# A change to a kernel

A Trainium2 kernel in Tile for eight cores. Each change is traced through the code before it is run; then its result is given, and at the end why.

## The inputs

From the reference program:

~~~python
D_MODEL = 1024
BATCH = 1
SEQ = 1024
DEPTH = 1
N_META = 16
MIX_WIDTH = D_MODEL
MIX_A = MIX_WIDTH // 2
MIX_B = MIX_WIDTH - MIX_A
N_POOL_GROUPS = 4
POOL_GROUP_DIM = MIX_A // N_POOL_GROUPS
POOL_WINDOWS = (2, 4, 8, 16)
N_CONV_HEADS = 8
CONV_WIDTH = 3
MIX_IN = MIX_A + 3 * MIX_B
N_PEER_HEADS = 8
N_KEYS = 128
N_EXPERTS = N_KEYS * N_KEYS
D_QUERY = 256
D_QUERY_HALF = D_QUERY // 2
PEER_TOPK = 16
TOKEN_BLOCK = 128
EPS = 1e-6
kernel_name = "hymba_pool_shortconv_peer_layer"
_drawn_inputs = setup_float32
def setup_float32(seed: int = 0) -> dict:
    key = jax.random.key(0)
    ks = jax.random.split(key, 16)
    f32 = jnp.float32
    nrm = lambda k, shape, scale: jax.random.normal(k, shape, f32) * scale
    gain = lambda k, shape: 1.0 + 0.02 * jax.random.normal(k, shape, f32)
    return {
        "x": jax.random.normal(ks[0], (BATCH, SEQ, D_MODEL), f32),
        "meta_tokens": nrm(ks[1], (N_META, D_MODEL), 1.0),
        "norm_mix_g": gain(ks[2], (DEPTH, D_MODEL)),
        "w_in": nrm(ks[3], (DEPTH, D_MODEL, MIX_IN), D_MODEL ** -0.5),
        "pool_w": nrm(ks[4], (DEPTH, N_POOL_GROUPS, POOL_GROUP_DIM, POOL_GROUP_DIM), POOL_GROUP_DIM ** -0.5),
        "pool_scale": 1.0 + 0.1 * jax.random.normal(ks[5], (DEPTH, MIX_A), f32),
        "conv_w": nrm(ks[6], (DEPTH, CONV_WIDTH, MIX_B), CONV_WIDTH ** -0.5),
        "norm_a_g": gain(ks[7], (DEPTH, MIX_A)),
        "norm_b_g": gain(ks[8], (DEPTH, MIX_B)),
        "w_out": nrm(ks[9], (DEPTH, MIX_WIDTH, D_MODEL), MIX_WIDTH ** -0.5),
        "norm_ffn_g": gain(ks[10], (DEPTH, D_MODEL)),
        "w_query": nrm(ks[11], (DEPTH, D_MODEL, N_PEER_HEADS * D_QUERY), D_MODEL ** -0.5),
        "sub_keys": nrm(ks[12], (DEPTH, N_PEER_HEADS, 2, N_KEYS, D_QUERY_HALF), D_QUERY_HALF ** -0.5),
        "expert_u": nrm(ks[13], (DEPTH, N_EXPERTS, D_MODEL), D_MODEL ** -0.5),
        "expert_v": nrm(ks[14], (DEPTH, N_EXPERTS, D_MODEL), 0.5),
        "norm_final_g": gain(ks[15], (D_MODEL,)),
    }
def setup_float32(seed=0):
    import zlib
    import numpy as np
    out = dict(_drawn_inputs(seed))
    spreads = {}
    factors = {'meta_tokens': 2.734,
     'norm_a_g': 30.076,
     'norm_b_g': 31.472,
     'norm_final_g': 23.553,
     'norm_ffn_g': 16.868}
    for name, (base, spread) in spreads.items():
        noise = np.random.default_rng([zlib.crc32(name.encode()), seed]).standard_normal(out[name].shape)
        drawn = base * np.exp(spread * noise) if base else spread * noise
        out[name] = __import__('jax').numpy.asarray(drawn.astype(out[name].dtype))
    for name, factor in factors.items():
        out[name] = (out[name] * factor).astype(out[name].dtype)
    return out
def setup_inputs():
    return {k: jnp.asarray(v).astype(jnp.bfloat16) for k, v in setup_float32(0).items()}
~~~

## The kernel

This version passes the check below. Parts that the changes do not touch are left out, as marked.

~~~python
from concourse import mybir
import concourse.bass as bass
from concourse.masks import make_identity
AF = mybir.ActivationFunctionType
OP = mybir.AluOpType
BF = mybir.dt.bfloat16
F32 = mybir.dt.float32
I32 = mybir.dt.int32
U32 = mybir.dt.uint32
GROUPS = [list(range(8))]
FGROUPS = [(0, 1, 2, 3, 4), (5,), (6,), (7,)]
EPS = 1e-6
G0 = 21
def input_shard_spec():
    a = ("core_a", "core_b", "hbm")
    return {"expert_u": (None, a, None), "expert_v": (None, a, None)}
def kernel(tc, ins, outs):
    nc = tc.nc
    out = outs[0]
    with tc.sbuf_pool(name="cst", bufs=1) as cst, \
         tc.sbuf_pool(name="big", bufs=1) as big, \
         tc.psum_pool(name="ps", bufs=2) as psp:
        def acc_tile(shape, name):
            return psp.tile(shape, F32, name=name, tag="acc", bufs=4)
        def tr_tile(shape, name, dt=BF):
            return psp.tile(shape, dt, name=name, tag="tr", bufs=2)
        def g_tile(shape, name, dt=F32):
            return psp.tile(shape, dt, name=name, tag="gg", bufs=2)
        ENG = mybir.EngineType
        chc = cst.tile([128, 32], F32, name="chc")
        gfc = cst.tile([128, 16], F32, name="gfc")
        xfT = cst.tile([128, 4, 8, 32], BF, name="xfT")
        gT = cst.tile([128, 3, 128], BF, name="gT")
        skT = cst.tile([128, 16, 128], BF, name="skT")
        ident = cst.tile([128, 128], BF, name="ident")
        identf = cst.tile([128, 128], F32, name="identf")
        onesb = cst.tile([128, 128], BF, name="onesb")
        mhalf = cst.tile([128, 1], F32, name="mhalf")
        epsc = cst.tile([128, 1], F32, name="epsc")
        warm = cst.tile([128, 1], F32, name="warm")
        iotaC = cst.tile([128, 128, 8], BF, name="iotaC")
        Z = cst.tile([128, 128], BF, name="Z")
        xT = big.tile([128, 8192], BF, name="xT", tag="xT")
        PIECES = [(0, 1), (1, 2), (2, 4)]
        xTp = [xT[:, 2048 * a:2048 * b].rearrange("p (r f) -> p r f", r=8) for a, b in PIECES]
        uv = ins["expert_u"][0].rearrange("(a p) d -> p a d", p=128)
        UN = {}
        UT = {}
        def load_u(a2):
            UN[a2] = cst.tile([128, 2, 1024], BF, name="un%d" % a2, tag="un", bufs=4)
            nc.sync.dma_start(out=UN[a2][:], in_=uv[:, 2 * a2:2 * a2 + 2, :])
        def load_ut(a2, engs):
            for i in range(2):
                a = 2 * a2 + i
                pu = tr_tile([128, 8, 128], "pu")
                for k in range(8):
                    nc.tensor.transpose(pu[:, k, :], UN[a2][:, i, k * 128:(k + 1) * 128], ident[:])
                ut = big.tile([128, 8, 128], BF, name="ut%d" % a, tag="ut", bufs=16)
                if engs[i] == "v":
                    nc.vector.tensor_copy(out=ut[:], in_=pu[:])
                else:
                    nc.scalar.copy(out=ut[:], in_=pu[:])
                UT[a] = ut
        with tc.sbuf_pool(name="fr", bufs=1, reuse_waits="tile") as fr:
            win = big.tile([128, 8, 2048], BF, name="win", tag="b1")
            wiv = ins["w_in"][0].rearrange("(k p) n -> p k n", p=128)
            CH = [0, 1, 4, 6, 5, 7, 2, 3]
            def load_win(q):
                nc.sync.dma_start(out=win[:, :, q * 256:(q + 1) * 256], in_=wiv[:, :, q * 256:(q + 1) * 256])
            rows = fr.tile([32, 128], BF, name="rows")
            rows2 = fr.tile([8, 128], BF, name="rows2")
            hm = fr.tile([32, 1024], BF, name="hm")
            pidu = fr.tile([32, 1], U32, name="pidu")
            nc.scalar.dma_start(out=pidu[:], in_=nc.partition_id_tensor[0:1, 0:1].partition_broadcast(32).rearrange("a b c -> a (b c)"))
            nc.scalar.dma_start(out=rows2[:], in_=ins["norm_mix_g"][0].rearrange("(a p) -> a p", p=128))
            nc.scalar.dma_start(out=hm[16:32, :], in_=ins["meta_tokens"][:, :])
            pid = nc.sync.partition_id()
            xin = ins["x"][0]
            xo = fr.tile([128, 1024], BF, name="xo")
            nc.sync.dma_start(out=xo[:], in_=xin[bass.ds(pid * 128, 128), :])
            nc.sync.dma_start(out=hm[0:16, :], in_=xin[bass.ds(((pid + 7) % 8) * 128 + 112, 16), :])
            for q in CH[0:2]:
                load_win(q)
            poolw = fr.tile([128, 4, 128], BF, name="poolw")
            nc.sync.dma_start(out=poolw[:], in_=ins["pool_w"][0].rearrange("g c d -> c g d"))
            for q in CH[2:]:
                load_win(q)
            wout = big.tile([128, 8, 1024], BF, name="wout", tag="b3")
            wov = ins["w_out"][0].rearrange("(k p) n -> p k n", p=128)
            for q in range(4):
                nc.sync.dma_start(out=wout[:, :, 256 * q:256 * q + 256], in_=wov[:, :, 256 * q:256 * q + 256])
            load_u(0)
            load_u(1)
            skn = cst.tile([128, 16, 128], BF, name="skn", tag="un", bufs=4)
# ... lines 95 to 97 left out
            with tc.manual_schedule(engines={ENG.PE, ENG.DVE, ENG.Activation, ENG.Pool}):
# ... lines 99 to 102 left out
                ri = fr.tile([32, 1], I32, name="ri")
# ... lines 104 to 110 left out
                pf = fr.tile([32, 4], F32, name="pf")
                sel = fr.tile([32, 16], BF, name="sel")
                fold = fr.tile([32, 16], BF, name="fold")
# ... lines 114 to 120 left out
                sqx = fr.tile([128, 8, 144], BF, name="sqx")
                xgT = fr.tile([128, 8, 144], BF, name="xgT")
                xrT = fr.tile([128, 8, 128], BF, name="xrT")
# ... lines 124 to 137 left out
                def xg(b):
                    nc.vector.tensor_tensor(out=xgT[:, 4 * b:4 * b + 4, 16:144], in0=pts[b][:], in1=gmb[:, 4 * b:4 * b + 4, :].to_broadcast([128, 4, 128]), op=OP.mult)
                def xs(b):
                    nc.scalar.activation(out=sqx[:, 4 * b:4 * b + 4, 16:144], in_=pts[b][:], func=AF.Square)
# ... lines 142 to 147 left out
                PJ = {}
                def proj(q):
                    ps = acc_tile([128, 2, 144], "pj%d" % q)
                    for i in range(2):
                        ct = 2 * q + i
                        for k in range(8):
                            nc.tensor.matmul(ps[:, i, :], lhsT=win[:, k, ct * 128:(ct + 1) * 128], rhs=xgT[:, k, :], start=(k == 0), stop=(k == 7))
                    PJ[q] = ps
# ... lines 156 to 158 left out
                rt = fr.tile([128, 144], F32, name="rt")
                rB = fr.tile([128, 144], F32, name="rB")
                rB2 = fr.tile([128, 144], F32, name="rB2")
# ... lines 162 to 166 left out
                f2 = big.tile([128, 8192], F32, name="f2", tag="b2")
# ... lines 168 to 173 left out
                cv = fr.tile([128, 4, 128], F32, name="cv")
                yb = fr.tile([128, 4, 128], F32, name="yb")
                pooled = fr.tile([128, 4, 128], BF, name="pooled")
                yT = fr.tile([128, 8, 128], BF, name="yT")
                sq = fr.tile([128, 8, 128], BF, name="sq")
                sd = fr.tile([128, 2, 128], F32, name="sd")
                rn = fr.tile([128, 2, 128], F32, name="rn")
                PN = {}
                r2 = rB[:].unsqueeze(1).to_broadcast([128, 2, 144])
                r22 = rB2[:].unsqueeze(1).to_broadcast([128, 2, 144])
                CUR = {}
                def a_in(q):
                    nc.vector.tensor_tensor(out=acopy[:, 2 * q:2 * q + 2, :], in0=PJ[q][:], in1=r2, op=OP.mult)
                def a_win(g, eng):
                    cur = acopy[:, g, :]
                    for lv in range(g + 1):
                        sh = 1 << lv
                        lo = 2 * sh - 1
                        nx = fr.tile([128, 144], F32, name="pl", tag="pl%d" % (g == 3), bufs=2)
                        eng.tensor_tensor(out=nx[:, lo:144], in0=cur[:, lo:144], in1=cur[:, lo - sh:144 - sh], op=OP.add)
                        cur = nx
                    CUR[g] = cur
                def a_out(g):
                    nc.vector.scalar_tensor_tensor(out=pooled[:, g, :], in0=CUR[g][:, 16:144], scalar=1.0 / (2 << g), in1=acopy[:, g, 16:144], op0=OP.mult, op1=OP.subtract)
                def a_mix(g):
                    nc.tensor.matmul(py[:, g, :], lhsT=poolw[:, g, :], rhs=pooled[:, g, :], start=True, stop=True)
                def a_sq(g):
                    nc.scalar.activation(out=sq[:, g, :], in_=py[:, g, :], func=AF.Square, scale=chc[:, g:g + 1])
                    nc.scalar.activation(out=ysa[:, g, :], in_=py[:, g, :], func=AF.Copy, scale=gfc[:, 8 + g:9 + g])
                def c_in(i):
                    nc.vector.tensor_tensor(out=ccopy[:, 2 * i:2 * i + 2, :], in0=PJ[4 + i][:], in1=r22, op=OP.mult)
                def v_in(i):
                    nc.vector.tensor_tensor(out=u[:, 2 * i:2 * i + 2, :], in0=PJ[6 + i][:], in1=ccopy[:, 2 * i:2 * i + 2, :], op=OP.mult)
                    for g in (2 * i, 2 * i + 1):
                        nc.scalar.activation(out=cv[:, g, :], in_=u[:, g, 14:142], func=AF.Copy, scale=chc[:, 12 + g:13 + g])
                def taps(i):
                    for tap in (1, 2):
                        for g in (2 * i, 2 * i + 1):
                            nc.vector.scalar_tensor_tensor(out=cv[:, g, :], in0=u[:, g, 14 + tap:142 + tap], scalar=chc[:, 12 + 4 * tap + g:13 + 4 * tap + g], in1=cv[:, g, :], op0=OP.mult, op1=OP.add)
                    (nc.gpsimd, nc.vector)[i].tensor_tensor(out=cv[:, 2 * i:2 * i + 2, :], in0=cv[:, 2 * i:2 * i + 2, :], in1=rB[:, 16:144].unsqueeze(1).to_broadcast([128, 2, 128]), op=OP.mult)
                def b_in(i):
                    sl = slice(2 * i, 2 * i + 2)
                    nc.vector.tensor_tensor(out=yb[:, sl, :], in0=PJ[2 + i][:, :, 16:144], in1=cv[:, sl, :], op=OP.mult)
                    nc.scalar.activation(out=sq[:, 4 + 2 * i:6 + 2 * i, :], in_=yb[:, sl, :], func=AF.Square)
                    nc.gpsimd.tensor_tensor(out=yT[:, 4 + 2 * i:6 + 2 * i, :], in0=yb[:, sl, :], in1=chc[:, 8 + 2 * i:10 + 2 * i].unsqueeze(2).to_broadcast([128, 2, 128]), op=OP.mult)
                def nrm_mm(br, ks):
                    if br not in PN:
                        PN[br] = tr_tile([128, 128], "pn%d" % br, F32)
                    for k in ks:
                        nc.tensor.matmul(PN[br][:], lhsT=onesb[:], rhs=sq[:, 4 * br + k, :], start=(k == 0), stop=(k == 3))
                def nrm(br):
                    nc.scalar.activation(out=sd[:, br, :], in_=PN[br][:], func=AF.Sqrt, scale=1.0 / 512.0, bias=epsc[:])
# ... lines 226 to 236 left out
                py = g_tile([128, 4, 128], "py")
# ... lines 238 to 268 left out
                def out_mm(q, br):
                    if q == 3:
                        po[(3, br)] = tr_tile([128, 2, 128], "po3%d" % br, F32)
                    elif (q // 2, br) not in po:
                        po[(q // 2, br)] = acc_tile([128, 4, 128], "po%d%d" % (q // 2, br))
                    pt_, o4 = (po[(3, br)], 6) if q == 3 else (po[(q // 2, br)], 4 * (q // 2))
                    for i in range(2):
                        dt = 2 * q + i
                        for k in range(4):
                            nc.tensor.matmul(pt_[:, dt - o4, :], lhsT=wout[:, 4 * br + k, dt * 128:(dt + 1) * 128], rhs=yT[:, 4 * br + k, :], start=(k == 0), stop=(k == 3 and br == 1))
                        if br == 0:
                            nc.tensor.matmul(pt_[:, dt - o4, :], lhsT=ident[:], rhs=xrT[:, dt, :], start=False, stop=True)
                sqh = fr.tile([128, 8, 128], BF, name="sqh")
                pnf = g_tile([128, 128], "pnf")
                rb4 = rn[:, 1, :].unsqueeze(1).to_broadcast([128, 2, 128])
                def h_b(q):
                    sl = slice(2 * q, 2 * q + 2)
                    ps_ = slice(0, 2) if q == 3 else slice(2 * (q % 2), 2 * (q % 2) + 2)
                    pk_ = 3 if q == 3 else q // 2
                    nc.vector.tensor_tensor(out=hT[:, sl, :], in0=po[(pk_, 1)][:, ps_, :], in1=rb4, op=OP.mult)
                    nc.vector.tensor_tensor(out=hT[:, sl, :], in0=hT[:, sl, :], in1=po[(pk_, 0)][:, ps_, :], op=OP.add)
                    nc.scalar.activation(out=sqh[:, sl, :], in_=hT[:, sl, :], func=AF.Square)
                    nc.gpsimd.tensor_tensor(out=hg[:, sl, :], in0=hT[:, sl, :], in1=chc[:, 24 + 2 * q:26 + 2 * q].unsqueeze(2).to_broadcast([128, 2, 128]), op=OP.mult)
                def h_n(q):
                    for i in range(2):
                        nc.tensor.matmul(pnf[:], lhsT=onesb[:], rhs=sqh[:, 2 * q + i, :], start=(q == 0 and i == 0), stop=(q == 3 and i == 1))
                out_mm(0, 0)
                nrm_mm(1, (0, 1))
# ... lines 297 to 310 left out
                sdf = fr.tile([128, 128], F32, name="sdf")
                rF = fr.tile([128, 128], F32, name="rF")
                nc.scalar.activation(out=sdf[:], in_=pnf[:], func=AF.Sqrt, scale=1.0 / 1024.0, bias=epsc[:])
                load_ut(0, "aa")
                for qa, qb in PIECES:
                    ts = slice(32 * qa, 32 * qb)
                    nc.vector.reciprocal(out=rF[:, ts], in_=sdf[:, ts])
                    for q in range(qa, qb):
                        tq = slice(32 * q, 32 * q + 32)
                        nc.vector.tensor_tensor(out=xfT[:, q], in0=hg[:, :, tq], in1=rF[:, tq].unsqueeze(1).to_broadcast([128, 8, 32]), op=OP.mult)
                with tc.collective(replica_groups=GROUPS, shared_outs=[xT[:]], sems=3, stream="ag") as cc:
                    for i, (qa, qb) in enumerate(PIECES):
                        cc.remote_dma_broadcast_einops(xTp[i], xfT[:, qa:qb].rearrange("p q k t -> p (q k t)"), remote_sem=cc.sems[i], repeat="R p f -> S p R f")
                        cc.wait_inc(cc.sems[i], 16, acquire=[xTp[i]])
                load_ut(1, "av")
                nc.scalar.activation(out=warm[:], in_=sdf[:, 0:1], func=AF.Gelu)
                h = cst.tile([128, 1024], F32, name="h")
                for hf in range(2):
                    pth = acc_tile([128, 4, 128], "pth%d" % hf)
                    for k in range(4):
                        nc.tensor.transpose(pth[:, k, :], hT[:, 4 * hf + k, :], identf[:])
                    nc.vector.tensor_copy(out=h[:, 512 * hf:512 * hf + 512], in_=pth[:].rearrange("p k t -> p (k t)"))
                for b in range(2):
                    pk = tr_tile([128, 8, 128], "pk")
                    for i in range(8):
                        nc.tensor.transpose(pk[:, i, :], skn[:, 8 * b + i, :], ident[:])
                    sv = skT[:].rearrange("p hp (kh kl) -> p hp kh kl", kl=16)[:, :, :, 8 * b:8 * b + 8]
                    pv_ = pk[:].rearrange("p i (hp kh) -> p hp kh i", kh=8)
                    if b == 0:
                        nc.scalar.copy(out=sv, in_=pv_)
                    else:
                        nc.vector.tensor_copy(out=sv, in_=pv_)
                zi = cst.tile([128, 128], F32, name="zi")
                zp = cst.tile([128, 1], I32, name="zp")
                zpf = cst.tile([128, 3], F32, name="zpf")
                nc.gpsimd.iota(iotaC[:], pattern=[[1, 128], [0, 8]], base=0, channel_multiplier=0, allow_small_or_imprecise_dtypes=True)
                nc.gpsimd.iota(zi[:], pattern=[[1, 128]], base=-64, channel_multiplier=0, allow_small_or_imprecise_dtypes=True)
                nc.gpsimd.iota(zp[:], pattern=[[0, 1]], base=0, channel_multiplier=1)
                nc.vector.tensor_scalar(out=zp[:], in0=zp[:], scalar1=15, scalar2=None, op0=OP.bitwise_and)
                nc.vector.tensor_copy(out=zpf[:, 0:1], in_=zp[:])
                nc.vector.tensor_scalar(out=zpf[:, 1:2], in0=zpf[:, 0:1], scalar1=4.0, scalar2=None, op0=OP.mult)
                nc.vector.tensor_scalar(out=Z[:], in0=zi[:], scalar1=zpf[:, 1:2], scalar2=None, op0=OP.is_equal)
                msel = cst.tile([64, 64], F32, name="msel")
                iv = identf[0:64, 0:64].rearrange("k (t c) -> k t c", c=4)
                mv = msel[:].rearrange("k (t c) -> k t c", c=4)
                nc.vector.tensor_copy(out=mv, in_=iv[:, :, 0:1].to_broadcast([64, 16, 4]))
                for c in range(1, 4):
                    nc.vector.tensor_tensor(out=mv, in0=mv, in1=iv[:, :, c:c + 1].to_broadcast([64, 16, 4]), op=OP.add)
                wq = big.tile([128, 8, 2048], BF, name="wq", tag="b2")
                nc.gpsimd.tensor_copy(out=wq[:, 0, ::256], in_=xT[:, 2048:2056])
        wqv = ins["w_query"][0].rearrange("(k p) n -> p k n", p=128)
        hq = []
        with tc.manual_schedule(engines={ENG.SP}):
            for q in range(8):
                nc.sync.dma_start(out=wq[:, :, q * 256:(q + 1) * 256], in_=wqv[:, :, q * 256:(q + 1) * 256])
            for a2 in range(3, 7):
                load_u(a2)
            gnat = cst.tile([128, 1024], BF, name="gnat")
            nc.sync.dma_start(out=gnat[:], in_=ins["norm_final_g"][:].partition_broadcast(128))
            gt = cst.tile([64, 256], BF, name="gt")
            for c in range(4):
                nc.sync.dma_start(out=gt[c:64:4, :], in_=ins["norm_final_g"][c * 256:(c + 1) * 256].partition_broadcast(16))
            for j in (5, 6, 7):
                ht = cst.tile([64, 256], F32, name="hq%d" % j)
                for c in range(4):
                    nc.sync.dma_start(out=ht[c:64:4, :], in_=h[16 * j:16 * j + 16, c * 256:(c + 1) * 256])
                hq.append(ht)
            load_u(7)
        hqs = {}
        for j in (5, 6, 7):
            hi = cst.tile([64, 256], BF, name="hqh%d" % j)
            lo = cst.tile([64, 256], BF, name="hql%d" % j)
            nc.gpsimd.tensor_copy(out=hi[:], in_=hq[j - 5][:])
            nc.gpsimd.tensor_tensor(out=lo[:], in0=hq[j - 5][:], in1=hi[:], op=OP.subtract)
            hqs[j] = (hi, lo)
        act = big.tile([128, 16, 1024], BF, name="act", tag="b1")
        precv = big.tile([128, 8, 1024], BF, name="precv", tag="b3")
        plast = cst.tile([128, 3, 1024], BF, name="plast")
        yalls = [nc.dram_tensor("yall%d" % fi, [8, 16 * len(fg), 1024], BF) for fi, fg in enumerate(FGROUPS)]
        units = [(a, "q0") for a in range(4)] + [(a, "q1") for a in range(4)] + [(a, 1) for a in range(4)]
        for a2 in range(2, 8):
            units += [(2 * a2, 0), (2 * a2 + 1, 0), (2 * a2, 1), (2 * a2 + 1, 1)]
        xq = xT[:, 0:4096].rearrange("p (q r k t) -> p q r k t", q=2, r=8, k=8)
        xh_ = xT[:, 4096:8192].rearrange("p (r q k t) -> p r q k t", q=2, r=8, k=8)
        def hidden(ui):
            a, kind = units[ui]
            nt = 2 if kind in ("q0", "q1") else 4
            j0 = {"q0": 0, "q1": 2, 0: 0, 1: 4}[kind]
            ph = acc_tile([128, 8, 16 * nt], "ph")
            for k in range(8):
                if kind == 0:
                    o_, r_ = ph[:].rearrange("p r (q t) -> p q r t", q=2), xq[:, :, :, k, :]
                elif kind == 1:
                    o_, r_ = ph[:].rearrange("p r (q t) -> p r q t", q=2), xh_[:, :, :, k, :]
                else:
                    o_, r_ = ph[:], xq[:, int(kind[1]), :, k, :]
                nc.tensor.matmul(o_, lhsT=UT[a][:, k, :], rhs=r_, start=(k == 0), stop=(k == 7))
            av = act[:, a, 128 * j0:128 * (j0 + nt)].rearrange("p (j r t) -> p r j t", j=nt, r=8)
            nc.scalar.activation(out=av, in_=ph[:].rearrange("p r (j t) -> p r j t", j=nt), func=AF.Gelu)
            if ui >= 9 and (ui - 9) % 4 == 0 and (ui - 9) // 4 + 2 < 8:
                load_ut((ui - 9) // 4 + 2, "aa")
        with tc.manual_schedule(engines={mybir.EngineType.PE}):
            for ui in range(7):
                hidden(ui)
            with tc.sbuf_pool(name="md", bufs=1, reuse_waits="tile") as md:
                qT = md.tile([128, 16, 128], BF, name="qT")
                s = md.tile([128, 16, 128], F32, name="s")
                def query(b):
                    pq = g_tile([128, 4, 128], "pq")
                    for i in range(4):
                        ct = 4 * b + i
                        for k in range(8):
                            nc.tensor.matmul(pq[:, i, :].rearrange("p (a t) -> p a t", a=4), lhsT=wq[:, k, ct * 128:(ct + 1) * 128], rhs=xfT[:, :, k, :], start=(k == 0), stop=(k == 7))
                    nc.scalar.copy(out=qT[:, 4 * b:4 * b + 4, :], in_=pq[:])
                def scores(b):
                    p_s = g_tile([128, 4, 128], "p_s")
                    for i in range(4):
                        ct = 4 * b + i
                        nc.tensor.matmul(p_s[:, i, :], lhsT=qT[:, ct, :], rhs=skT[:, ct, :], start=True, stop=True)
                    nc.scalar.copy(out=s[:, 4 * b:4 * b + 4, :], in_=p_s[:])
                for b in range(4):
                    hidden(7 + b)
# ... lines 433 to 437 left out
                m16 = md.tile([128, 8, 2, 16], F32, name="m16")
                ix = md.tile([128, 8, 2, 16], U32, name="ix")
                ixb = md.tile([128, 8, 2, 16], BF, name="ixb")
                for hd in range(8):
                    for p in range(2):
                        sv = s[:, 2 * hd + p, :]
                        s2 = md.tile([128, 128], F32, name="s2", bufs=2)
# ... lines 445 to 451 left out
                for p in range(2):
                    nc.scalar.copy(out=ixr[:, p], in_=ixb[:, :, p, :].unsqueeze(3).to_broadcast([128, 8, 16, 16]))
                code = md.tile([128, 8, 50], I32, name="code")
                C = md.tile([128, 8, 50], F32, name="C")
# ... lines 456 to 458 left out
                for a0, na, nb in ((0, 1, 16), (1, 1, 8), (2, 1, 5), (3, 1, 4), (4, 1, 3), (5, 3, 2), (8, 8, 1)):
                    w = na * nb
                    nc.gpsimd.iota(code[:, :, off:off + w].rearrange("p h (a b) -> p h a b", b=nb), pattern=[[0, 8], [16, na], [1, nb]], base=16 * a0, channel_multiplier=0)
                    nc.vector.tensor_tensor(
                        out=C[:, :, off:off + w].rearrange("p h (a b) -> p h a b", b=nb),
# ... lines 464 to 468 left out
                t16 = md.tile([128, 8, 16], F32, name="t16")
                for hd in range(8):
                    c2 = md.tile([128, 50], F32, name="c2", bufs=2)
# ... lines 472 to 474 left out
                d16 = md.tile([128, 8, 16], F32, name="d16")
                nc.vector.tensor_tensor(out=d16[:], in0=t16[:], in1=t16[:, :, 0:1].to_broadcast([128, 8, 16]), op=OP.subtract)
                e16 = md.tile([128, 8, 16], F32, name="e16")
                nc.scalar.activation(out=e16[:], in_=d16[:], func=AF.Exp)
                z8 = md.tile([128, 8], F32, name="z8")
                nc.vector.tensor_reduce(out=z8[:], in_=e16[:], axis=mybir.AxisListType.X, op=OP.add)
                nc.vector.reciprocal(out=z8[:], in_=z8[:])
                gib = md.tile([128, 3, 8, 16], BF, name="gib")
                nc.vector.tensor_tensor(out=gib[:, 2], in0=e16[:], in1=z8[:].unsqueeze(2).to_broadcast([128, 8, 16]), op=OP.mult)
                ab = md.tile([128, 2, 8, 16], I32, name="ab")
                t16i = t16[:].bitcast(I32)
                nc.vector.tensor_scalar(out=ab[:, 0], in0=t16i, scalar1=4, scalar2=15, op0=OP.logical_shift_right, op1=OP.bitwise_and)
                nc.vector.tensor_scalar(out=ab[:, 1], in0=t16i, scalar1=15, scalar2=None, op0=OP.bitwise_and)
                abb = md.tile([128, 2, 8, 16], BF, name="abb")
                nc.vector.tensor_copy(out=abb[:], in_=ab[:])
                iotaA = md.tile([128, 16, 16], BF, name="iotaA")
                nc.gpsimd.iota(iotaA[:], pattern=[[1, 16], [0, 16]], base=0, channel_multiplier=0, allow_small_or_imprecise_dtypes=True)
                for p in range(2):
                    eq = md.tile([128, 8, 16, 16], BF, name="eq", bufs=1)
                    nc.vector.tensor_tensor(out=eq[:], in0=abb[:, p].unsqueeze(2).to_broadcast([128, 8, 16, 16]), in1=iotaA[:].unsqueeze(1).to_broadcast([128, 8, 16, 16]), op=OP.is_equal)
                    nc.vector.tensor_tensor(out=eq[:], in0=eq[:], in1=ixr[:, p], op=OP.mult)
                    for n in (8, 4, 2):
                        nc.vector.tensor_tensor(out=eq[:, :, 0:n, :], in0=eq[:, :, 0:n, :], in1=eq[:, :, n:2 * n, :], op=OP.add)
# ... lines 498 to 501 left out
                for i in range(3):
                    nc.tensor.transpose(pgi[:, i, :], gib[:, i].rearrange("p h s -> p (h s)"), ident[:])
                nc.vector.tensor_copy(out=gT[:], in_=pgi[:])
        with tc.sbuf_pool(name="lt", bufs=1, reuse_waits="tile") as lt:
            grecv = big.tile([128, 8, 8, 256], BF, name="grecv", tag="b2")
            VT = []
            with tc.collective(replica_groups=GROUPS, shared_outs=[grecv[:], precv[:], plast[:]] + [y_[:, :, :] for y_ in yalls], sems=21, stream="gp") as cc, \
                 tc.manual_schedule(engines={ENG.PE, ENG.DVE, ENG.Activation, ENG.Pool}):
                state = {}
                def g_sub(j, sub):
                    if sub == 0:
                        state["Gs"] = lt.tile([128, 128, 16], BF, name="Gs", bufs=3)
                    Gs = state["Gs"]
                    t0 = 16 * j + 8 * sub
                    A = lt.tile([128, 128, 8], BF, name="A", bufs=3)
                    B = lt.tile([128, 128, 8], BF, name="B", bufs=3)
                    Ag = lt.tile([128, 128, 8], BF, name="Ag", bufs=3)
                    bc = lambda i: gT[:, i, t0:t0 + 8].unsqueeze(1).to_broadcast([128, 128, 8])
                    nc.vector.tensor_tensor(out=A[:], in0=iotaC[:], in1=bc(0), op=OP.is_equal)
                    (nc.gpsimd, nc.vector)[sub].tensor_tensor(out=Ag[:], in0=A[:], in1=bc(2), op=OP.mult)
                    g_send()
                    nc.vector.tensor_tensor(out=B[:], in0=iotaC[:], in1=bc(1), op=OP.is_equal)
                    for tq in range(2):
                        pg = g_tile([128, 4, 128], "pg")
                        for t in range(4):
                            nc.tensor.matmul(pg[:, t, :], lhsT=B[:, :, 4 * tq + t], rhs=Ag[:, :, 4 * tq + t], start=True, stop=True)
                        c = 8 * sub + 4 * tq
                        nc.scalar.copy(out=Gs[:, :, c:c + 4].rearrange("p i t -> p t i"), in_=pg[:])
                    if sub == 1:
                        state["send"] = (j, Gs)
                def g_send():
                    if "send" in state:
                        j, Gs = state.pop("send")
                        cc.remote_dma_broadcast_einops(grecv[:, j], Gs[:].rearrange("p (s a) t -> p s (a t)", s=8), remote_sem=cc.sems[j], rearrange="R p S f -> S p R f")
                        cc.wait_inc(cc.sems[j], 16, acquire=[grecv[:, j]])
                def g_next():
                    if gq:
                        g_sub(*gq.pop(0))
                    else:
                        g_send()
                def gate(j):
                    for ah in range(2):
                        av = act[:, 8 * ah:8 * ah + 8, j * 128:(j + 1) * 128].rearrange("p a (r t) -> p a r t", r=8)
                        gv = grecv[:, j].rearrange("p r (a t) -> p a r t", t=16)[:, 8 * ah:8 * ah + 8]
                        nc.vector.tensor_tensor(out=av, in0=av, in1=gv, op=OP.mult)
                gq = [(j, sub) for j in range(8) for sub in range(2)]
                for ui in range(G0, 36):
# ... lines 549 to 551 left out
                    if ui >= 34:
                        gate(ui - 34)
                nc.scalar.activation(out=warm[:], in_=gT[:, 2, 0:1], func=AF.Sqrt)
                xl = big.tile([128, 8192], BF, name="xl", tag="xT")
                pSv = xl[:, 0:2048].rearrange("p (b f) -> p b f", b=2)
                ynat = xl[:, 2048:3072]
                ylast = xl[0:64, 3072:3840].rearrange("p (b f) -> p b f", b=3)
                S4 = grecv[:].rearrange("p j r f -> p (j r f)")[:, 0:8192].bitcast(F32).rearrange("p (r f) -> p r f", r=4)
                fs = cst.tile([128, 16], F32, name="fs")
                vvw = ins["expert_v"][0].rearrange("(a p) d -> p a d", p=128)
                for a in range(16):
                    vt = big.tile([128, 1024], BF, name="vt%d" % a, tag="ut", bufs=16)
                    nc.sync.dma_start(out=vt[:], in_=vvw[:, a, :])
                    VT.append(vt)
                def send_y(fi, y):
                    yall = yalls[fi]
                    cc.remote_dma_broadcast_einops(yall[:, :, :].rearrange("r t f -> r (t f)").rearrange("r (p f) -> r p f", p=y.shape[0]), y, remote_sem=cc.sems[17 + fi], repeat="R p f -> S R p f")
                    cc.wait_inc(cc.sems[17 + fi], 16, acquire=[yall[:, :, :]])
                    fg = FGROUPS[fi]
                    r0, n = 16 * fg[0], 16 * len(fg)
                    nc.sync.dma_start(out=out[0].rearrange("(r q) d -> r q d", r=8)[:, r0:r0 + n, :], in_=yall[:, :, :])
                def rstd_fin(dst, src, n0, n1):
                    nc.scalar.activation(out=fs[n0:n1, 8 + dst:9 + dst], in_=src, func=AF.Sqrt, scale=1.0 / 1024.0, bias=epsc[n0:n1, :])
                    nc.vector.reciprocal(out=fs[n0:n1, dst:dst + 1], in_=fs[n0:n1, 8 + dst:9 + dst])
                def nat_sum(fi, part):
                    ps_ = slice(16 * FGROUPS[fi][0], 16 * FGROUPS[fi][-1] + 16)
                    if part == 0:
                        nc.vector.tensor_tensor(out=S4[ps_, 0:2], in0=precv[ps_, 0:2], in1=precv[ps_, 2:4], op=OP.add)
                        nc.vector.tensor_tensor(out=S4[ps_, 2:4], in0=precv[ps_, 4:6], in1=precv[ps_, 6:8], op=OP.add)
                    else:
                        nc.vector.tensor_tensor(out=S4[ps_, 0:2], in0=S4[ps_, 0:2], in1=S4[ps_, 2:4], op=OP.add)
                        nc.vector.tensor_tensor(out=S4[ps_, 1], in0=S4[ps_, 1], in1=h[ps_, :], op=OP.add)
                        nc.vector.tensor_tensor(out=S4[ps_, 0], in0=S4[ps_, 0], in1=S4[ps_, 1], op=OP.add)
                        nc.scalar.activation(out=ynat[ps_, :], in_=S4[ps_, 0], func=AF.Square, accum_out=fs[ps_, 12:13])
                        rstd_fin(0, fs[ps_, 12:13], ps_.start, ps_.stop)
                def nat_out(fi):
                    ps_ = slice(16 * FGROUPS[fi][0], 16 * FGROUPS[fi][-1] + 16)
                    nc.vector.scalar_tensor_tensor(out=ynat[ps_, :], in0=S4[ps_, 0], scalar=fs[ps_, 0:1], in1=gnat[ps_, :], op0=OP.mult, op1=OP.mult)
                    send_y(fi, ynat[ps_, :])
                PF = {}
                def last_mm(j, cs):
                    if j not in PF:
                        PF[j] = tr_tile([64, 256], "pfin", F32)
                        for part in range(2):
                            nc.tensor.matmul(PF[j][:], lhsT=ident[0:64, 0:64], rhs=hqs[j][part][:], start=(part == 0), stop=False)
                    for c in cs:
                        nc.tensor.matmul(PF[j][:], lhsT=Z[:, 64 - c:128 - c], rhs=plast[:, j - 5, c * 256:(c + 1) * 256], start=False, stop=(c == 3))
                def last_sq(j):
                    nc.scalar.activation(out=ylast[:, j - 5, :], in_=PF[j][:], func=AF.Square, accum_out=fs[0:64, j:j + 1])
                def last_out(j):
                    pm = g_tile([64, 1], "pm")
                    nc.tensor.matmul(pm[:], lhsT=msel[:], rhs=fs[0:64, j:j + 1], start=True, stop=True)
                    rstd_fin(j - 4, pm[:], 0, 64)
                    nc.vector.scalar_tensor_tensor(out=ylast[:, j - 5, :], in0=PF[j][:], scalar=fs[0:64, j - 4:j - 3], in1=gt[:], op0=OP.mult, op1=OP.mult)
                    send_y(j - 4, ylast[:, j - 5, :])
                for j in range(8):
                    pv = [acc_tile([128, 512], "pv%d" % i) for i in range(2)]
                    pS = pSv[:, j % 2, :]
                    order = [(a, hf) for a in range(16) for hf in range(2)] if j < 7 else [(a, hf) for hf in range(2) for a in range(16)]
                    for oi, (a, hf) in enumerate(order):
                        nc.tensor.matmul(pv[hf][:], lhsT=act[:, a, j * 128:(j + 1) * 128], rhs=VT[a][:, hf * 512:(hf + 1) * 512], start=(a == 0), stop=(a == 15))
                        if oi % 8 == 7 and j < 2:
                            g_next()
                        if oi == 1 and 1 <= j < 7:
                            gate(j + 1)
                        if oi == 11 and j == 5:
                            nat_sum(0, 0)
                        if oi == 3 and j == 6:
                            nat_sum(0, 1)
                        if oi == 23 and j == 6:
                            nat_out(0)
                        if oi == 17 and j == 6:
                            last_mm(5, range(4))
                            last_sq(5)
                        if oi == 27 and j == 6:
                            last_out(5)
                        if j == 7 and oi == 15:
                            nc.vector.tensor_copy(out=pS[:, 0:256], in_=pv[0][:, 0:256])
                            nc.scalar.copy(out=pS[:, 256:512], in_=pv[0][:, 256:512])
                            cc.remote_dma_broadcast_einops(plast[:, 2, 0:512], pS[:, 0:512], remote_sem=cc.sems[15], rearrange="R (S p) f -> S (R p) f")
                            cc.wait_inc(cc.sems[15], 16, acquire=[plast[:, 2, 0:512]])
                        if j == 7 and oi == 17:
                            last_mm(6, range(4))
                            last_sq(6)
                        if j == 7 and oi == 25:
                            last_out(6)
                    if j < 7:
                        nc.vector.tensor_copy(out=pS[:, 0:512], in_=pv[0][:])
                        nc.scalar.copy(out=pS[:, 512:1024], in_=pv[1][:])
                    if j < 5:
                        cc.remote_dma_broadcast_einops(precv[16 * j:16 * j + 16, :, :], pS, remote_sem=cc.sems[8 + j], rearrange="R (S p) f -> S p R f")
                        cc.wait_inc(cc.sems[8 + j], 16, acquire=[precv[16 * j:16 * j + 16, :, :]])
                    elif j < 7:
                        cc.remote_dma_broadcast_einops(plast[:, j - 5, :], pS, remote_sem=cc.sems[8 + j], rearrange="R (S p) f -> S (R p) f")
                        cc.wait_inc(cc.sems[8 + j], 16, acquire=[plast[:, j - 5, :]])
                    else:
                        nc.vector.tensor_copy(out=pS[:, 512:768], in_=pv[1][:, 0:256])
                        nc.scalar.copy(out=pS[:, 768:1024], in_=pv[1][:, 256:512])
                        cc.remote_dma_broadcast_einops(plast[:, 2, 512:1024], pS[:, 512:1024], remote_sem=cc.sems[16], rearrange="R (S p) f -> S (R p) f")
                        cc.wait_inc(cc.sems[16], 16, acquire=[plast[:, 2, 512:1024]])
                last_mm(7, (0, 1))
                last_mm(7, (2, 3))
                last_sq(7)
                last_out(7)
~~~

## The check

Each version is built for the chip and then run in the instruction-level simulator with its race detector on. The run must end, and the outputs must be finite and agree with the reference within bounds. A version can fail by a data race, a semaphore race, a deadlock, NaN or inf, wrong values, a read of memory that it has not written, or a refusal by the build. The simulator fills memory that was never written with NaN and refuses most reads of bytes that still belong to an earlier tile. Tile gives a tile its slot at its first write; tiles of one tag take their slots in the order in which the code first writes them, while other ready work may be reordered; a deadlock over slots is found when the kernel is built.

## Change 1, to the kernel above

~~~diff
--- before.py
+++ after.py
@@ -8,7 +8,7 @@
 I32 = mybir.dt.int32
 U32 = mybir.dt.uint32
 GROUPS = [list(range(8))]
-FGROUPS = [(0, 1, 2, 3, 4), (5,), (6,), (7,)]
+FGROUPS = [(0, 1, 2, 3), (4,), (5,), (6,), (7,)]
 EPS = 1e-6
 G0 = 21
 def input_shard_spec():
@@ -370,22 +370,22 @@
             gt = cst.tile([64, 256], BF, name="gt")
             for c in range(4):
                 nc.sync.dma_start(out=gt[c:64:4, :], in_=ins["norm_final_g"][c * 256:(c + 1) * 256].partition_broadcast(16))
-            for j in (5, 6, 7):
+            for j in (4, 5, 6, 7):
                 ht = cst.tile([64, 256], F32, name="hq%d" % j)
                 for c in range(4):
                     nc.sync.dma_start(out=ht[c:64:4, :], in_=h[16 * j:16 * j + 16, c * 256:(c + 1) * 256])
                 hq.append(ht)
             load_u(7)
         hqs = {}
-        for j in (5, 6, 7):
+        for j in (4, 5, 6, 7):
             hi = cst.tile([64, 256], BF, name="hqh%d" % j)
             lo = cst.tile([64, 256], BF, name="hql%d" % j)
-            nc.gpsimd.tensor_copy(out=hi[:], in_=hq[j - 5][:])
-            nc.gpsimd.tensor_tensor(out=lo[:], in0=hq[j - 5][:], in1=hi[:], op=OP.subtract)
+            nc.gpsimd.tensor_copy(out=hi[:], in_=hq[j - 4][:])
+            nc.gpsimd.tensor_tensor(out=lo[:], in0=hq[j - 4][:], in1=hi[:], op=OP.subtract)
             hqs[j] = (hi, lo)
         act = big.tile([128, 16, 1024], BF, name="act", tag="b1")
         precv = big.tile([128, 8, 1024], BF, name="precv", tag="b3")
-        plast = cst.tile([128, 3, 1024], BF, name="plast")
+        plast = cst.tile([128, 4, 1024], BF, name="plast")
         yalls = [nc.dram_tensor("yall%d" % fi, [8, 16 * len(fg), 1024], BF) for fi, fg in enumerate(FGROUPS)]
         units = [(a, "q0") for a in range(4)] + [(a, "q1") for a in range(4)] + [(a, 1) for a in range(4)]
         for a2 in range(2, 8):
@@ -505,7 +505,8 @@
         with tc.sbuf_pool(name="lt", bufs=1, reuse_waits="tile") as lt:
             grecv = big.tile([128, 8, 8, 256], BF, name="grecv", tag="b2")
             VT = []
-            with tc.collective(replica_groups=GROUPS, shared_outs=[grecv[:], precv[:], plast[:]] + [y_[:, :, :] for y_ in yalls], sems=21, stream="gp") as cc, \
+            yrecv = lt.tile([64, 8, 256], BF, name="yrecv")
+            with tc.collective(replica_groups=GROUPS, shared_outs=[grecv[:], precv[:], plast[:], yrecv[:]] + [y_[:, :, :] for y_ in yalls], sems=22, stream="gp") as cc, \
                  tc.manual_schedule(engines={ENG.PE, ENG.DVE, ENG.Activation, ENG.Pool}):
                 state = {}
                 def g_sub(j, sub):
@@ -555,15 +556,20 @@
                 xl = big.tile([128, 8192], BF, name="xl", tag="xT")
                 pSv = xl[:, 0:2048].rearrange("p (b f) -> p b f", b=2)
                 ynat = xl[:, 2048:3072]
-                ylast = xl[0:64, 3072:3840].rearrange("p (b f) -> p b f", b=3)
+                ylast = xl[0:64, 3072:4096].rearrange("p (b f) -> p b f", b=4)
                 S4 = grecv[:].rearrange("p j r f -> p (j r f)")[:, 0:8192].bitcast(F32).rearrange("p (r f) -> p r f", r=4)
-                fs = cst.tile([128, 16], F32, name="fs")
+                fs = cst.tile([128, 20], F32, name="fs")
                 vvw = ins["expert_v"][0].rearrange("(a p) d -> p a d", p=128)
                 for a in range(16):
                     vt = big.tile([128, 1024], BF, name="vt%d" % a, tag="ut", bufs=16)
                     nc.sync.dma_start(out=vt[:], in_=vvw[:, a, :])
                     VT.append(vt)
                 def send_y(fi, y):
+                    if fi == 4:
+                        cc.remote_dma_broadcast_einops(yrecv[:], y, remote_sem=cc.sems[17 + fi], repeat="R p f -> S p R f")
+                        cc.wait_inc(cc.sems[17 + fi], 16, acquire=[yrecv[:]])
+                        nc.sync.dma_start(out=out[0].rearrange("(r q) (c f) -> q c r f", r=8, c=4)[112:128].rearrange("q c r f -> (q c) r f"), in_=yrecv[:])
+                        return
                     yall = yalls[fi]
                     cc.remote_dma_broadcast_einops(yall[:, :, :].rearrange("r t f -> r (t f)").rearrange("r (p f) -> r p f", p=y.shape[0]), y, remote_sem=cc.sems[17 + fi], repeat="R p f -> S R p f")
                     cc.wait_inc(cc.sems[17 + fi], 16, acquire=[yall[:, :, :]])
@@ -582,8 +588,8 @@
                         nc.vector.tensor_tensor(out=S4[ps_, 0:2], in0=S4[ps_, 0:2], in1=S4[ps_, 2:4], op=OP.add)
                         nc.vector.tensor_tensor(out=S4[ps_, 1], in0=S4[ps_, 1], in1=h[ps_, :], op=OP.add)
                         nc.vector.tensor_tensor(out=S4[ps_, 0], in0=S4[ps_, 0], in1=S4[ps_, 1], op=OP.add)
-                        nc.scalar.activation(out=ynat[ps_, :], in_=S4[ps_, 0], func=AF.Square, accum_out=fs[ps_, 12:13])
-                        rstd_fin(0, fs[ps_, 12:13], ps_.start, ps_.stop)
+                        nc.scalar.activation(out=ynat[ps_, :], in_=S4[ps_, 0], func=AF.Square, accum_out=fs[ps_, 18:19])
+                        rstd_fin(0, fs[ps_, 18:19], ps_.start, ps_.stop)
                 def nat_out(fi):
                     ps_ = slice(16 * FGROUPS[fi][0], 16 * FGROUPS[fi][-1] + 16)
                     nc.vector.scalar_tensor_tensor(out=ynat[ps_, :], in0=S4[ps_, 0], scalar=fs[ps_, 0:1], in1=gnat[ps_, :], op0=OP.mult, op1=OP.mult)
@@ -595,60 +601,60 @@
                         for part in range(2):
                             nc.tensor.matmul(PF[j][:], lhsT=ident[0:64, 0:64], rhs=hqs[j][part][:], start=(part == 0), stop=False)
                     for c in cs:
-                        nc.tensor.matmul(PF[j][:], lhsT=Z[:, 64 - c:128 - c], rhs=plast[:, j - 5, c * 256:(c + 1) * 256], start=False, stop=(c == 3))
+                        nc.tensor.matmul(PF[j][:], lhsT=Z[:, 64 - c:128 - c], rhs=plast[:, j - 4, c * 256:(c + 1) * 256], start=False, stop=(c == 3))
                 def last_sq(j):
-                    nc.scalar.activation(out=ylast[:, j - 5, :], in_=PF[j][:], func=AF.Square, accum_out=fs[0:64, j:j + 1])
+                    nc.scalar.activation(out=ylast[:, j - 4, :], in_=PF[j][:], func=AF.Square, accum_out=fs[0:64, j + 10:j + 11])
                 def last_out(j):
                     pm = g_tile([64, 1], "pm")
-                    nc.tensor.matmul(pm[:], lhsT=msel[:], rhs=fs[0:64, j:j + 1], start=True, stop=True)
-                    rstd_fin(j - 4, pm[:], 0, 64)
-                    nc.vector.scalar_tensor_tensor(out=ylast[:, j - 5, :], in0=PF[j][:], scalar=fs[0:64, j - 4:j - 3], in1=gt[:], op0=OP.mult, op1=OP.mult)
-                    send_y(j - 4, ylast[:, j - 5, :])
+                    nc.tensor.matmul(pm[:], lhsT=msel[:], rhs=fs[0:64, j + 10:j + 11], start=True, stop=True)
+                    rstd_fin(j - 3, pm[:], 0, 64)
+                    nc.vector.scalar_tensor_tensor(out=ylast[:, j - 4, :], in0=PF[j][:], scalar=fs[0:64, j - 3:j - 2], in1=gt[:], op0=OP.mult, op1=OP.mult)
+                    send_y(j - 3, ylast[:, j - 4, :])
                 for j in range(8):
-                    pv = [acc_tile([128, 512], "pv%d" % i) for i in range(2)]
                     pS = pSv[:, j % 2, :]
-                    order = [(a, hf) for a in range(16) for hf in range(2)] if j < 7 else [(a, hf) for hf in range(2) for a in range(16)]
-                    for oi, (a, hf) in enumerate(order):
-                        nc.tensor.matmul(pv[hf][:], lhsT=act[:, a, j * 128:(j + 1) * 128], rhs=VT[a][:, hf * 512:(hf + 1) * 512], start=(a == 0), stop=(a == 15))
+                    if j < 7:
+                        order = [(a, hf * 512, 512) for a in range(16) for hf in range(2)]
+                    else:
+                        order = [(a, c0, w) for c0, w in ((0, 512), (512, 256), (768, 256)) for a in range(16)]
+                    pv = {}
+                    for oi, (a, c0, w) in enumerate(order):
+                        if c0 not in pv:
+                            pv[c0] = acc_tile([128, w], "pv%d" % c0)
+                        nc.tensor.matmul(pv[c0][:], lhsT=act[:, a, j * 128:(j + 1) * 128], rhs=VT[a][:, c0:c0 + w], start=(a == 0), stop=(a == 15))
                         if oi % 8 == 7 and j < 2:
                             g_next()
                         if oi == 1 and 1 <= j < 7:
                             gate(j + 1)
-                        if oi == 11 and j == 5:
+                        if oi == 11 and j == 4:
                             nat_sum(0, 0)
-                        if oi == 3 and j == 6:
+                        if oi == 3 and j == 5:
                             nat_sum(0, 1)
-                        if oi == 23 and j == 6:
+                        if oi == 15 and j == 5:
                             nat_out(0)
-                        if oi == 17 and j == 6:
-                            last_mm(5, range(4))
-                            last_sq(5)
-                        if oi == 27 and j == 6:
-                            last_out(5)
+                        if oi == 17 and j in (5, 6, 7):
+                            last_mm(j - 1, range(4))
+                            last_sq(j - 1)
+                        if oi == (33 if j == 7 else 27) and j in (5, 6, 7):
+                            last_out(j - 1)
                         if j == 7 and oi == 15:
-                            nc.vector.tensor_copy(out=pS[:, 0:256], in_=pv[0][:, 0:256])
-                            nc.scalar.copy(out=pS[:, 256:512], in_=pv[0][:, 256:512])
-                            cc.remote_dma_broadcast_einops(plast[:, 2, 0:512], pS[:, 0:512], remote_sem=cc.sems[15], rearrange="R (S p) f -> S (R p) f")
-                            cc.wait_inc(cc.sems[15], 16, acquire=[plast[:, 2, 0:512]])
-                        if j == 7 and oi == 17:
-                            last_mm(6, range(4))
-                            last_sq(6)
-                        if j == 7 and oi == 25:
-                            last_out(6)
+                            nc.vector.tensor_copy(out=pS[:, 0:512], in_=pv[0][:])
+                            cc.remote_dma_broadcast_einops(plast[:, 3, 0:512], pS[:, 0:512], remote_sem=cc.sems[15], rearrange="R (S p) f -> S (R p) f")
+                            cc.wait_inc(cc.sems[15], 16, acquire=[plast[:, 3, 0:512]])
+                        if j == 7 and oi == 31:
+                            nc.vector.tensor_copy(out=pS[:, 512:768], in_=pv[512][:])
                     if j < 7:
                         nc.vector.tensor_copy(out=pS[:, 0:512], in_=pv[0][:])
-                        nc.scalar.copy(out=pS[:, 512:1024], in_=pv[1][:])
-                    if j < 5:
+                        nc.scalar.copy(out=pS[:, 512:1024], in_=pv[512][:])
+                    if j < 4:
                         cc.remote_dma_broadcast_einops(precv[16 * j:16 * j + 16, :, :], pS, remote_sem=cc.sems[8 + j], rearrange="R (S p) f -> S p R f")
                         cc.wait_inc(cc.sems[8 + j], 16, acquire=[precv[16 * j:16 * j + 16, :, :]])
                     elif j < 7:
-                        cc.remote_dma_broadcast_einops(plast[:, j - 5, :], pS, remote_sem=cc.sems[8 + j], rearrange="R (S p) f -> S (R p) f")
-                        cc.wait_inc(cc.sems[8 + j], 16, acquire=[plast[:, j - 5, :]])
+                        cc.remote_dma_broadcast_einops(plast[:, j - 4, :], pS, remote_sem=cc.sems[8 + j], rearrange="R (S p) f -> S (R p) f")
+                        cc.wait_inc(cc.sems[8 + j], 16, acquire=[plast[:, j - 4, :]])
                     else:
-                        nc.vector.tensor_copy(out=pS[:, 512:768], in_=pv[1][:, 0:256])
-                        nc.scalar.copy(out=pS[:, 768:1024], in_=pv[1][:, 256:512])
-                        cc.remote_dma_broadcast_einops(plast[:, 2, 512:1024], pS[:, 512:1024], remote_sem=cc.sems[16], rearrange="R (S p) f -> S (R p) f")
-                        cc.wait_inc(cc.sems[16], 16, acquire=[plast[:, 2, 512:1024]])
+                        nc.scalar.copy(out=pS[:, 768:1024], in_=pv[768][:])
+                        cc.remote_dma_broadcast_einops(plast[:, 3, 512:1024], pS[:, 512:1024], remote_sem=cc.sems[16], rearrange="R (S p) f -> S (R p) f")
+                        cc.wait_inc(cc.sems[16], 16, acquire=[plast[:, 3, 512:1024]])
                 last_mm(7, (0, 1))
                 last_mm(7, (2, 3))
                 last_sq(7)
~~~

### Trace

1. Hunks in order.
 - `FGROUPS` becomes `[(0, 1, 2, 3), (4,), (5,), (6,), (7,)]`: five groups, so five `yalls`.
 - The `hq`, `hqh` and `hql` tiles gain j=4, indexed `j - 4`; `plast` grows to four blocks.
 - New `yrecv` [64, 8, 256] BF in `lt`, added to `shared_outs`; `sems` 21 to 22.
 - `ylast` becomes `xl[0:64, 3072:4096]` with b=4; `fs` gets 20 columns.
 - `send_y` has a branch for `fi == 4` using `yrecv` and one output DMA.
 - Sum column moves from 12 to 18; the last-block columns become `j + 10`, with `j - 3` for the results.
 - The matmul loop uses `(a, c0, w)`; j=7 has three accumulators of 512, 256 and 256 columns.
 - `nat_sum` and `nat_out` come one j earlier; `last_mm`, `last_sq` and `last_out` run at j=5, 6, 7 for block j-1.
 - Sends: `precv` for j<4, `plast` for j=4..7.

2. Added residuals. `for j in (4, 5, 6, 7)` appends `hq[0..3]`, and `hq[j - 4][:]` picks 0 for j=4 and 3 for j=7. For j=4 the DMA reads `h[64:80, ...]`, written by the `pth` copies. The four loads `ht[c:64:4, :]` cover all 64 rows. GpSimd reads SBUF only. Every `hqs[j][part]` used by `last_mm(4..7)` exists.

3. Space. `cst` grows by 2048 (`plast`) + 1024 + 512 + 512 + 16 = 4112 bytes per partition before padding, and `lt` by 8 * 256 * 2 = 4096.
 - `big`: 16384 + 16 * 2048 + 32768 + 32768 + 16384 = 131072.
 - Old `cst` from printed tiles: about 46.7 KB (`un` 16384, `plast` 6144, `skT` 4096, `h` 4096, hq family 6144, the rest small).
 - `lt` now: Gs 3 * 4096, A, B and Ag 9 * 2048, `yrecv` 4096 = 34816.
 - `md`: `qT` 4096, `s` 8192, `ixr` 8192 (from its use), `eq` 4096, and the rest about 11.5 KB, near 36.1 KB.

 `lt` stays below `md`, so the peak grows by the 4112 of `cst` alone. The old sum of about 213.9 KB is already past about 208 KiB, yet the code builds. So the budget is either nearer the 224 KiB (229376) that the Trainium skill's SBUF page gives as active, or the sum is not plain. The new figure is about 218.1 KB, below 229376. Some lines are left out, so the total cannot be formed exactly here; a refusal for space stays possible but is not shown.

4. Does `yrecv` receive remote bytes over live `md` data? It sits in `lt`, which follows `md`, and likely overlays an early tile such as `qT`. It is named in `shared_outs` when the collective opens, as `grecv[:]` is over `wq`. The `md` work ends in `nc.vector.tensor_copy(out=gT[:], in_=pgi[:])` and nothing there waits for the "gp" collective, so a wait for that space has no cycle. The local read is behind `wait_inc(cc.sems[17 + fi], 16, acquire=[yrecv[:]])`. How the builder orders a peer's write behind a pool's reuse is not printed; the declaration is the printed line it rests on.

5. Semaphores. Blocks use 0..7 (G), 8..14 (j=0..6), 15 and 16 (halves of j=7), and 17 + fi = 17..21 for fi=0..4. 22 sems hold index 21. Each index is sent once and waited for once at 16. `yalls[4]` is declared but never written or read, so it can feed nothing stale.

6. `fi == 4` shapes. `y` is `ylast[:, 3, :]`, [64, 256]; `repeat="R p f -> S p R f"` matches [64, 8, 256], the form used for `xTp`. Output: `(r q) (c f) -> q c r f` with r=8, c=4 gives [128, 4, 8, 256]; `[112:128]` leaves 16. Steps q 1024 and c 256 merge, since 1024 = 4 * 256, into 64 rows. Is row p equal to 4t + c? `gt[c:64:4, :]` and `ht[c:64:4, :]` say so. Tokens 112 to 127 belong to j=7. It agrees.

7. Other sends. fi=0: `y` has 64 rows of 1024, `yall0` is [8, 64, 1024], output rows 0..63. fi=1: j=4, [64, 256] = 16384 elements = 16 * 1024, output rows 64..79. fi=2 and 3 give 80 and 96. All 128 rows per r are written once.

8. `fs` columns. `rstd_fin(dst)` uses dst and 8 + dst: 0..4 and 8..12. Sums: j=4..7 at 14..17, natural at 18. No column is shared, and 18 < 20. `last_out(4)` uses dst 1 and scalar `fs[0:64, 1:2]`; j=7 uses dst 4 and `4:5`. The old sum column 12 would have met 8 + 4; the move avoids that.

9. Natural part. `nat_sum(0, 0)` at j=4, oi=11 reads `precv[0:64]`; block 3 was sent at the end of j=3 with sem 11 and acquired. S4 covers `grecv` elements 0..8191, blocks j=0..3. `gate(j + 1)` had used block 3 at j=2, and gates 6 and 7 read elements from 12288 up. Rows 64..127 of `precv` are neither written nor read. `ynat[0:64]` is written by Square, then by `nat_out`, which follows `nat_sum(0, 1)` at oi=3 with oi=15.

10. Last blocks. j=4 sends `plast[:, 0]` with sem 12 and j=6 sends `plast[:, 2]`; j=7 fills `plast[:, 3]` in halves. `last_mm(4)` at j=5, oi=17 reads index 0 after its acquire; `last_mm(6)` at j=7 reads 2. `last_mm(7, (0, 1))` and `(2, 3)` read index 3 after both waits, `stop` falling at c=3.

11. PSUM. Tags acc 4, tr 2, gg 2 make 8 banks. First trip: `pv[0]` is made at oi=0 and `pv[512]` at oi=1, each before its first matmul. At j=7, `pv[0]`, `pv[512]` and `pv[768]` start at oi=0, 16 and 32; the last can take the slot of j=6's `pv[0]`, freed by the copy on DVE at the end of j=6. Each `start` clears a whole bank held by one tile alone. PF[4] is finished by `last_out(4)` at j=5, two before PF[6] takes its slot at j=7; PF[7] takes PF[5]'s, finished at j=6.

12. Last trip. oi=15 closes a=15 of `pv[0]`, oi=31 that of `pv[512]`, and oi=47 `pv[768]`. Copies land in `pS` 0:512, 512:768 and 768:1024; the second send covers 512:1024 after both writers. `last_out(6)` at oi=33 follows `last_sq(6)` at 17.

13. Could a cycle between cores arise? At j=5 the sends run y0, y1, then `pS`; at j=6 y2 then `pS`. PE waits at `last_mm(4)` only for the peers' j=4 sends, which precede any of their own j=5 waits. All cores run the same order, so the waits always point backwards.

14. Weighing. Values, columns, indices, sems and banks agree throughout. The riskiest new access is the peers' write to `yrecv` over old `md` bytes, closed by `yrecv[:]` in `shared_outs` with `acquire=[yrecv[:]]`. Space is the other residual risk, without evidence of overflow. The forecast is a pass.

Verdict before the run: it passes the check (chance of passing: 77 in 100).

### Result

The version was refused by the build.

~~~text
ValueError: Not enough space for pool "lt" with 34 kb per partition, max_allocated=0 in MemoryType.SB. There was 30.15625 kb per partition left
Pool allocated at kernel.py:574
~~~

## Trying a fix

The message says that pool "lt" asks for 34 KB per partition and that 30.15625 KB is left. From the code, `Gs` takes 3 * 4096 bytes and `A`, `B` and `Ag` take 9 * 2048, which is 30 KB. The added `yrecv`, 8 * 256 * 2 = 4096 bytes, makes the 34. The change's other tiles add 4112 bytes to `cst` before padding, so both growths together exceed the room; without `yrecv` the pool fits with 160 bytes over. A repair has to give the received block 4 KB that is already allocated. `precv` now receives only rows 0 to 63, for j<4, and `nat_sum` reads only those, so rows 64 to 127 are free. They are already in `shared_outs`, which needs no new tile and keeps the single output DMA from SBUF.

~~~diff
--- before.py
+++ after.py
@@ -506,6 +506,6 @@
             grecv = big.tile([128, 8, 8, 256], BF, name="grecv", tag="b2")
             VT = []
-            yrecv = lt.tile([64, 8, 256], BF, name="yrecv")
-            with tc.collective(replica_groups=GROUPS, shared_outs=[grecv[:], precv[:], plast[:], yrecv[:]] + [y_[:, :, :] for y_ in yalls], sems=22, stream="gp") as cc, \
+            yrecv = precv[:].rearrange("p r f -> p (r f)")[64:128, 0:2048].rearrange("p (r f) -> p r f", r=8)
+            with tc.collective(replica_groups=GROUPS, shared_outs=[grecv[:], precv[:], plast[:]] + [y_[:, :, :] for y_ in yalls], sems=22, stream="gp") as cc, \
                  tc.manual_schedule(engines={ENG.PE, ENG.DVE, ENG.Activation, ENG.Pool}):
                 state = {}
~~~

The pool "lt" falls back to 30 KB against 30.15625 KB left, and no other pool grows. The view keeps the shape [64, 8, 256], and its bytes meet none of the `precv` rows 0 to 63. The read for `out` still waits for `cc.sems[21]` through the acquired view. New risks are the send from partitions 0 to 63 into 64 to 127, the narrow margin of 160 bytes, and the unused `yalls[4]` in `shared_outs`. A pass is likely. Chance of passing: 82 in 100.

The patched version passed the check.

The pass confirms that "lt" fits without the tile and that the view's send, wait and output DMA satisfy the check; the patched version was not run on a chip. The patch cures the fault and gives up only a separate tile. "A repair has to give the received block 4 KB that is already allocated" is too strict: freeing 3936 bytes in `cst` would also do by arithmetic, untested. `yalls[4]` stays declared and unused.

## Why change 1 failed

The rule is that `lt` must fit in what the pools still open beside it, `cst` and `big`, leave of a partition. The Trainium skill's SBUF page gives roughly 208 KiB as usable on trn2, after 16 KiB of DMA scratch. Before the change no line guarded the fit. The smaller `cst` and a 30 KiB `lt` simply fitted. Without the growth of `cst`, roughly 34990 bytes would have been left, before any padding of small tiles, and `lt` with `yrecv` (34816) would just have fitted by arithmetic (not run).

On a chip. The build refuses this version, so no program exists and nothing reaches a chip.

The trace in hindsight. Step 3 went wrong. It found `lt` at 34816 and the growth of `cst` at 4112, the right numbers before padding, then said "`lt` stays below `md`, so the peak grows by the 4112 of `cst` alone". Its `md` of 36.1 KB charged 8192 bytes for `ixr`, whose creation is not among the printed lines. Without it the printed `md` tiles make 27952, below `lt`. The build refused `lt` and not `md`, which opens earlier beside the same two pools, so `md` likely needs no more than the 30880 bytes left.

The inflated `md` put the passing kernel at 213.9 KB, past 208 KiB, and the step raised the limit to the active 224 KiB, though the SBUF page subtracts 16 KiB of DMA scratch. That contradiction should have cast doubt on `md`.

With printed tiles alone, new `cst` 50732 + `big` 131072 + `lt` 34816 = 216620, over about 208 KiB; the old version gives 46620 + 131072 + 30720 = 208412, which fits. Step 4 discussed an overlay that was never allocated, and step 14's "without evidence of overflow" repeats the mistake. The patched version keeps the shape and the sends of steps 5 and 6 and changes only where the block lands.

To carry over. When a change adds tiles to a long-lived pool and to a later scoped one, sum each scoped pool with the long-lived ones in bytes against 208 KiB; if the passing version comes out over the limit, recheck the sum before moving the limit.
